# A change to a kernel

A Trainium2 kernel in Tile. Each change is traced through the code before it is run; then its result is given, and at the end why.

## The inputs

From the reference program:

~~~python
D_MODEL = 1024
BATCH = 1
SEQ = 256
DEPTH = 2
CHUNK = 128
N_SGU_GROUPS = 8
SGU_WIDTH = D_MODEL
SGU_GROUP = SGU_WIDTH // N_SGU_GROUPS
DIFF_HEAD_DIM = 64
N_DIFF_HEADS = D_MODEL // (2 * DIFF_HEAD_DIM)
DIFF_QK_WIDTH = N_DIFF_HEADS * 2 * DIFF_HEAD_DIM
DIFF_V_WIDTH = N_DIFF_HEADS * 2 * DIFF_HEAD_DIM
Q_BLOCK = 128
ROPE_THETA = 10000.0
N_BRANCH = 2
IN_WIDTH = 2 * SGU_WIDTH + 2 * DIFF_QK_WIDTH + DIFF_V_WIDTH + N_BRANCH * D_MODEL
SPLITS = [SGU_WIDTH, 2 * SGU_WIDTH, 2 * SGU_WIDTH + DIFF_QK_WIDTH,
          2 * SGU_WIDTH + 2 * DIFF_QK_WIDTH,
          2 * SGU_WIDTH + 2 * DIFF_QK_WIDTH + DIFF_V_WIDTH]
D_FF = 2816
ALPHA = (2.0 * DEPTH) ** 0.25
BETA = (8.0 * DEPTH) ** -0.25
LN_EPS = 1e-5
DEPTH_2 = 1
GRID_W = 64
CTX_LEN = 256
NA_HEADS = 8
NA_HEAD_DIM = 64
NA_WIN_ROWS = 8
NA_WIN_COLS = 16
GLA_HEADS = 4
GLA_DK = 64
GLA_DV = 128
GLA_GATE_RANK = 16
GLA_GATE_TAU = 16.0
GLA_LOG_ALPHA_MIN = -1.0
GLA_CHUNK = 64
N_MOD = 6
NORM_EPS = 1e-6
def setup_inputs(seed=0):
    out = dict(first_inputs(seed))
    for name, value in second_inputs(seed + 1).items():
        if name != "x":
            out[name + "_2"] = value
    return out
def setup_inputs(seed=0):
    import zlib
    import numpy as np
    out = dict(_drawn_inputs(seed))
    spreads = {}
    factors = {'gate_b': 8.0,
     'sgu_ln_g': 8.0,
     'sgu_ln_b': 8.0,
     'sgu_b': 8.0,
     'lam': 3.629,
     'diff_ln_g': 8.0,
     'b_mod_2': 2.829,
     'norm1_g_2': 5.413,
     'norm2_g_2': 3.695,
     'na_q_norm_g_2': 8.0,
     'na_k_norm_g_2': 8.0,
     'na_rpb_2': 8.0,
     'gla_norm_g_2': 8.0}
    for name, (base, spread) in spreads.items():
        noise = np.random.default_rng([zlib.crc32(name.encode()), seed]).standard_normal(out[name].shape)
        drawn = base * np.exp(spread * noise) if base else spread * noise
        out[name] = __import__('jax').numpy.asarray(drawn.astype(out[name].dtype))
    for name, factor in factors.items():
        out[name] = (out[name] * factor).astype(out[name].dtype)
    return out
~~~

## The kernel

This version passes the check below. Parts that the changes do not touch are left out, as marked.

~~~python
import math
from contextlib import ExitStack
import numpy as np
import concourse.bass as bass
import concourse.tile as tile
from concourse import mybir
from concourse._compat import with_exitstack
F32 = mybir.dt.float32
F32R = mybir.dt.float32r
BF16 = mybir.dt.bfloat16
I32 = mybir.dt.int32
AF = mybir.ActivationFunctionType
ALU = mybir.AluOpType
AX = mybir.AxisListType
PSUM = bass.MemoryType.PSUM
D = 1024
DEPTH = 2
D_FF = 2816
ALPHA = (2.0 * DEPTH) ** 0.25
LN_EPS = 1e-5
B2 = 2.5
MV = 0.3
MA = 0.1
MP = 0.2
HB = 5
BL = 0.6
NSLOT = 8
NRAW = 4
P = 128
def lam_init(layer):
    return 0.8 - 0.6 * math.exp(-0.3 * layer)
def block512(src, idx, c0, pieces=None, nk=8):
    pieces = pieces or [(src, c0, 512)]
    return [[(idx, 2 * i + j, pieces) for j in range(2)] for i in range(nk // 2)]
def rows1024(src, idx, k):
    return [(idx, k, [(src, 0, 512)]), (idx, k, [(src, 512, 512)])]
class Group:
    tiles = (0, 1)
    def __init__(self, name, slots, entries, first, last, parts=1):
        self.name, self.slots, self.entries = name, slots, entries
        self.first, self.last, self.parts = first, last, parts
def pair(name, blocks, parts=1):
    slots, entries = [], []
    for b, bl in enumerate(blocks):
        for s in bl:
            slots.append(s)
            entries.append([(s[0][1], b), (s[1][1], b)])
    return Group(name, slots, entries, True, True, parts)
def ffn_groups(ix, w1="ffn_w1", w3="ffn_w3", w2="ffn_w2"):
    out = []
    for j in range(5):
        out.append(pair("gu", [block512(w1, ix, 512 * j), block512(w3, ix, 512 * j)], 1 if j == 0 else 2))
    out.append(pair("gu5", [block512(None, ix, 0, [(w1, 2560, 256), (w3, 2560, 256)])]))
    cuts = [0, 4, 8, 14, 22]
    for a, b in zip(cuts, cuts[1:]):
        out.append(Group("w2", [rows1024(w2, ix, k) for k in range(a, b)],
                         [[(k, 0), (k, 1)] for k in range(a, b)], a == 0, b == 22))
    return out
def wide(name, src, ix, c0, parts=2):
    return pair(name, [block512(src, ix, c0), block512(src, ix, c0 + 512)], parts)
def mixer_groups(l):
    i = (l,)
    return [
        wide("q", "w_in", i, 2048, 1), wide("k", "w_in", i, 3072), wide("val", "w_in", i, 4096),
        wide("u", "w_in", i, 0), wide("v", "w_in", i, 1024),
        wide("gate0", "w_in", i, 5120), wide("wbA", "w_branch", (l, 0), 0),
        wide("gate1", "w_in", i, 6144), wide("wbB", "w_branch", (l, 1), 0, 1),
        wide("wout", "w_out", i, 0, 1),
    ]
def second_groups():
    i = (0,)
    w = "w_in_2"
    def tall(name, src):
        return Group(name, [rows1024(src, i, k) for k in range(4)], [[(k, 0), (k, 1)] for k in range(4)], True, True)
    out = [
# ... lines 76 to 83 left out
        g.tiles = (2, 3, 0, 1)
    return out
def stages():
    out = []
    for l in range(DEPTH):
        out += [("ffn", l, 0, ffn_groups((l, 0))), ("mixer", l, 0, mixer_groups(l)),
                ("ffn", l, 1, ffn_groups((l, 1)))]
    out += [("second", 0, 0, second_groups()),
            ("ffn2", 0, 0, ffn_groups((0,), "w_ffn_gate_2", "w_ffn_up_2", "w_ffn_down_2"))]
    return out
def pack_weights(inputs, groups):
    slots = [s for g in groups for s in g.slots]
    out = np.empty((len(slots), P, 1024), np.float32)
    for n, s in enumerate(slots):
        for j, (idx, k, pieces) in enumerate(s):
            c = 512 * j
            for src, c0, w in pieces:
                out[n, :, c:c + w] = inputs[src][idx][k * P:(k + 1) * P, c0:c0 + w]
                c += w
    return out
# ... lines 104 to 117 left out
    same = j // 64 == i // 64
# ... lines 119 to 123 left out
def bias_layout(rpb):
    q, k = np.arange(256)[:, None], np.arange(256)[None, :]
    cq, ck = q % 64, k % 64
    start = np.clip(cq - 8, 0, 48)
    inside = (ck >= start) & (ck < start + 16)
    b = rpb[:, k // 64 - q // 64 + 7, np.clip(ck - cq, -15, 15) + 15]
    b = np.where(inside[None], b, np.float32(-1e30))
    return np.ascontiguousarray(b.reshape(2, 4, 2, P, 256).transpose(2, 0, 3, 1, 4))
KINDS = {AF.Silu: "silu", AF.Gelu: "gelu", AF.Exp: "exp", AF.Tanh: "exp", AF.Ln: "ln"}
class Emitter:
    def __init__(self, nc):
        self.nc = nc
        self.now = 0.0
        self.dve_t = 0.0
        self.act_t = 0.0
        self.dma_t = 0.0
        self.held = 0
        self.tasks = []
        self.table = None
        self.current = None
        self.locks = {}
        self.fill = None
    def _n(self, ap):
        n = 1
        for d in ap.shape[1:]:
            n *= d
        return n
    def V(self, fn, out, n=None):
        n = n if n is not None else self._n(out)
        self.dve_t = max(self.dve_t, self.now) + 0.08 + n / 960.0
        fn()
        return self.dve_t + MV
    def tt(self, out, a, b, op):
        return self.V(lambda: self.nc.vector.tensor_tensor(out=out, in0=a, in1=b, op=op), out)
    def stt(self, out, a, s, b, op0, op1, accum=None):
        kw = {"accum_out": accum} if accum is not None else {}
        return self.V(lambda: self.nc.vector.scalar_tensor_tensor(
            out=out, in0=a, scalar=s, in1=b, op0=op0, op1=op1, **kw), out)
    def ts(self, out, a, s1, op0, s2=None, op1=None):
        kw = {"op1": op1} if op1 is not None else {}
        return self.V(lambda: self.nc.vector.tensor_scalar(
            out=out, in0=a, scalar1=s1, scalar2=s2, op0=op0, **kw), out)
    def vcopy(self, out, a):
        return self.V(lambda: self.nc.vector.tensor_copy(out, a), out)
    def A(self, out, a, func, **kw):
        n = self._n(out)
        kind = KINDS.get(func)
        if kind and kind != self.table:
            self.act_t = max(self.act_t, self.now) + 1.3
            self.table = kind
        self.act_t = max(self.act_t, self.now) + 0.2 + n / 1200.0
        self.nc.scalar.activation(out=out, in_=a, func=func, **kw)
        return self.act_t + MA
    def acopy(self, out, a):
        n = self._n(out)
        self.act_t = max(self.act_t, self.now) + 0.2 + n / 1200.0
        self.nc.scalar.copy(out=out, in_=a)
        return self.act_t + MA
    def mm(self, out, lhsT, rhs, start, stop, passes=1):
        n = self._n(out)
        self.now += (max(n, 64) / 2400.0 + 0.0025) * passes
        self.nc.tensor.matmul(out, lhsT=lhsT, rhs=rhs, start=start, stop=stop)
        return self.now + MP
    def transpose(self, out, a, ident):
        self.now += 0.11
        self.nc.tensor.transpose(out, a, ident)
        return self.now + MP
    def spawn(self, gen):
        self.tasks.append([0.0, gen])
    def _ready(self, w):
        return w() if callable(w) else w <= self.now
    def par(self, *gens):
        left = [len(gens)]
        def run(g):
            yield from g
            left[0] -= 1
        at = next((i + 1 for i, task in enumerate(self.tasks) if task is self.current), len(self.tasks))
        self.tasks[at:at] = [[0.0, run(g)] for g in gens]
        yield lambda: left[0] == 0
# ... lines 203 to 215 left out
    def step(self):
        self.run_tasks()
        if self.fill:
            self.fill()
    def wait(self, cond, what=""):
        n = 0
        while not cond():
            self.step()
            if cond():
                return
            self.now += 0.2
            n += 1
            assert n < 5000, ("stuck", what)
    def drain(self):
        self.wait(lambda: not self.tasks, "drain")
    def lock(self, name, items):
        self.locks[name] = [(0.0, i) for i in items]
    def _free(self, name):
        return [f for f in self.locks[name] if f[0] <= self.now]
    def _take(self, name):
        f = min(self._free(name), key=lambda f: f[0])
        self.locks[name].remove(f)
        return f[1]
    def acquire(self, name):
        yield lambda: bool(self._free(name))
        return self._take(name)
    def acquire2(self, name):
        yield lambda: len(self._free(name)) >= 2
        return self._take(name), self._take(name)
    def release(self, name, item, at=0.0):
        self.locks[name].append((at, item))
@with_exitstack
def block_kernel(ctx, tc, ins, out, nstages=None):
    nc = tc.nc
    ctx.enter_context(tc.manual_schedule())
    E = Emitter(nc)
    sb = ctx.enter_context(tc.tile_pool(name="sb", bufs=1))
    pp = ctx.enter_context(tc.tile_pool(name="pp", bufs=1, space=PSUM))
    uid = [0]
    def T(shape, dt=F32, tag=None):
        uid[0] += 1
        nm = f"t{uid[0]}"
        return sb.tile(shape, dt, name=nm, tag=tag or nm)
# ... lines 259 to 265 left out
    S = {"dma": 0, "split": 0, "use": 0, "step": 0}
# ... lines 267 to 276 left out
    def load_next():
        n = S["dma"]
        nc.sync.dma_start(out=raw[n % NRAW], in_=ins["w"][n])
        E.dma_t = max(E.dma_t, E.now) + 1.46
        raw_at[n] = E.dma_t + 2.0
        S["dma"] += 1
# ... lines 283 to 286 left out
        hi, lo = slot[:2]
        r = raw[n % NRAW]
        E.act_t = max(E.act_t, raw_at[n])
        e = E.acopy(hi, r)
        E.dve_t = max(E.dve_t, e)
# ... lines 292 to 295 left out
    def consumed(n):
        slot = held.pop(n)
        if slot[2] is not None and extra[slot[2]] == "retiring":
            extra[slot[2]] = "gone"
        else:
            free.append(slot)
    def join(key, hi, lo):
        assert extra.get(key, "gone") == "gone"
        extra[key] = "in"
        free.append((hi, lo, key))
    def retire(*keys):
        for key in keys:
            if extra.get(key, "gone") == "in":
                mine = [s for s in free if s[2] == key]
                if mine:
                    free.remove(mine[0])
                extra[key] = "gone" if mine else "retiring"
    def gone(key):
        return extra.get(key, "gone") == "gone"
    def can_split():
        return S["split"] < nslots and bool(free)
    def fill():
        while can_split() and raw_at[S["split"]] < E.now + 0.5:
            ahead = (first_step[S["split"]] - S["step"]) * 1.29
            lim = B2 if ahead < HB else (BL if E.held == 0 else 0.0)
            if max(E.dve_t, E.act_t) >= E.now + lim:
                break
            split_next()
    E.fill = fill
    mm = [pp.tile([P, 2, 512], F32, name=f"mm{t}") for t in range(2)]
    mmfree = [True, True]
    E.lock("tr", [pp.tile([P, 512], F32, name=f"tr{i}") for i in range(2)])
    sm_tile = pp.tile([P, 2, 512], F32, name="sm")
    E.lock("sm", [sm_tile])
    ident = T([P, P])
    nc.scalar.dma_start(out=ident, in_=ins["ident"])
    identb = T([P, P], BF16)
    maskb = T([P, P], BF16)
    nc.gpsimd.memset(maskb, 0.0)
    nc.gpsimd.affine_select(out=maskb, in_=maskb, pattern=[[-1, P]], compare_op=ALU.is_ge, fill=-1e30,
                            base=0, channel_multiplier=1)
    def bload(dst, src1d, n=D):
        nc.gpsimd.dma_start(out=dst, in_=src1d.unsqueeze(0).to_broadcast([P, n]))
    inv = T([P, 1])
    nc.gpsimd.memset(inv, -1.0 / D)
    x = [T([P, D]) for _ in range(2)]
    xT = [(T([P, 8, P], F32R), T([P, 8, P], F32R)) for _ in range(2)]
    xready = [0, 0]
    xhalf = [set(), set()]
# ... lines 345 to 348 left out
    def tab_task(*srcs, wait=0.0):
        d = {}
        def go():
            yield E.now + wait
            for i, src in enumerate(srcs):
                d[i] = yield from E.acquire("tab")
                bload(d[i], src)
        E.spawn(go())
        return d
    def tab_done(d, *which):
        for i in which:
            E.release("tab", d[i])
    def big(i, shape, dt=F32):
        assert gone(f"big{i}")
        return T(shape, dt, tag=f"big{i}")
    def join_big(*which):
        for i in which:
            a = big(i, [P, 2, 1024], F32R)
            join(f"big{i}", a[:, 0], a[:, 1])
    def join_h2(j):
        join(f"h2_{j}", T([P, 1024], F32R, f"h2_{2 * j}"), T([P, 1024], F32R, f"h2_{2 * j + 1}"))
    def rsqrt(v, y, t, eps, scale=None):
        one_col = v.shape[-1] == 1
        def square():
            if one_col:
                E.stt(t, y, y, v, ALU.mult, ALU.mult)
            else:
                E.tt(t, y, y, ALU.mult)
                E.tt(t, t, v, ALU.mult)
        if scale is None:
            E.ts(v, v, eps, ALU.add)
        else:
            E.ts(v, v, scale, ALU.mult, eps, ALU.add)
        E.ts(t.bitcast(I32), v.bitcast(I32), 1, ALU.logical_shift_right)
        E.ts(y.bitcast(I32), t.bitcast(I32), -1, ALU.mult, -553440320, ALU.add)
        square()
        E.stt(y, t, 1.66063108, y, ALU.subtract, ALU.mult)
        square()
        E.stt(t, t, -2.25160819, t, ALU.add, ALU.mult)
        E.stt(y, t, 2.28137177, y, ALU.add, ALU.mult)
        E.dve_t += 1.0
        return E.dve_t + 0.1
    def transpose4(src, hi, lo, w=4, scale=None):
        tr = yield from E.acquire("tr")
        for i in range(w):
            e = E.transpose(tr[:, i * P:(i + 1) * P], src[:, i * P:(i + 1) * P], ident)
        yield e
        trv = tr[:, :w * P].rearrange("p (k n) -> p k n", n=P)
        if scale is None:
            E.acopy(hi, trv)
        else:
            E.A(hi, trv, AF.Identity, scale=scale)
        yield E.act_t - 0.2
        if scale is None:
            e = E.tt(lo, trv, hi.bitcast(F32), ALU.subtract)
        else:
            e = E.stt(lo, trv, scale, hi.bitcast(F32), ALU.mult, ALU.subtract)
        E.release("tr", tr, e)
        return e
    def layernorm(y, dst, g, b, s, junk):
        halves = [slice(512 * h, 512 * h + 512) for h in range(2)]
        e = E.stt(s[:, 2:3], s[:, 0:1], s[:, 1:2], inv, ALU.add, ALU.mult)
        E.dve_t += 0.1
        yield e
        E.A(junk, y, AF.Square, bias=s[:, 2:3], accum_out=s[:, 3:4])
        e = E.act_t
        for c in halves:
            E.stt(y[:, c], y[:, c], s[:, 2:3], g[:, c], ALU.add, ALU.mult)
        yield e
        rsqrt(s[:, 3:4], s[:, 4:5], s[:, 5:6], LN_EPS, 1.0 / D)
        return [E.stt(dst[:, c], y[:, c], s[:, 4:5], b[:, c], ALU.mult, ALU.add) for c in halves]
    def residual_ln(t, tg, ti, final, after=None):
# ... lines 421 to 428 left out
        mmfree[t] = True
        ends = yield from layernorm(y, x[t], g, b, s, x[t])
        def half(h, e):
            c = slice(512 * h, 512 * h + 512)
            k = slice(4 * h, 4 * h + 4)
            yield e
            if final:
                nc.scalar.dma_start(out=out[0, t * P:(t + 1) * P, c], in_=x[t][:, c])
            elif after is None:
                yield from transpose4(x[t][:, c], xT[t][0][:, k], xT[t][1][:, k])
                xdone(t, h)
        yield from E.par(*[half(h, e) for h, e in enumerate(ends)])
        E.held -= 1
        E.release("tmp", y)
        E.release("stat", s)
        if t == 1:
            tab_done(tg, ti, ti + 1)
        if after is not None:
            yield from after(t)
    def merge_half(t, h, y, e, flags):
        yield e
        k = slice(4 * h, 4 * h + 4)
        yield from transpose4(y[:, 512 * h:512 * h + 512], xT[t][0][:, k], xT[t][1][:, k], scale=0.5)
        flags["m"][t] = 8 if flags["m"][t] else 4
    def xdone(t, h):
        xhalf[t].add(h)
        xready[t] = 8 if len(xhalf[t]) == 2 else 4 if 0 in xhalf[t] else 0
    def xreset(t):
        xhalf[t].clear()
        xready[t] = 0
    def run_group(g, lhs, ready, evac, width=None, mark=None):
        tiles = g.tiles
# ... lines 461 to 507 left out
    def xT_lhs(t):
        return [lambda k: xT[t][0][:, k], lambda k: xT[t][1][:, k]]
    def x_ready(t):
        return xready[t]
    def ffn(groups, scale, tail, joins=True):
        hT = [None] * 6
        E.lock("half", [T([P, 512], tag=f"hx{i}") for i in range(4)])
# ... lines 515 to 534 left out
        def h_lhs(t):
            n = slice(t * P, t * P + P)
            return [lambda k: hT[k // 4][:, 0, k % 4, n], lambda k: hT[k // 4][:, 1, k % 4, n]]
# ... lines 538 to 544 left out
                def ev(t):
                    xreset(t)
                    return tail(t)
# ... lines 548 to 576 left out
    def mixer(l, groups, final=False, before_second=False):
        E.lock("ex", [T([P, 2, 256], tag=f"hx{i}") for i in range(3)])
        qT = big(0, [P, 2, 8, P])
        kT = big(1, [P, 8, 256])
        M = {}
        def lazy(i):
            yield lambda: gone(f"big{i}")
            if i not in M:
                M[i] = big(i, [P, 2, D])
            return M[i]
        th0 = [T([P, D], tag=f"b5{c}") for c in "ab"]
        hT2 = []
        F = {n: [0, 0] for n in ("q", "k", "val", "ha", "hb", "m", "o", "hbgo", "sgu")}
# ... lines 590 to 626 left out
        def evac_val(t):
            val = yield from lazy(2)
            for h in range(2):
                e = E.acopy(val[:, t, 512 * h:512 * h + 512], mm[t][:, h])
            mmfree[t] = True
            yield e
            F["val"][t] = 1
        heads = [(t, h) for t in range(2) for h in range(8)]
        ss = [None, None]
        def att_worker():
            while heads:
                t, h = heads.pop(0)
                yield lambda: F["q"][t] and all(F["k"][:t + 1]) and all(F["val"][:t + 1])
                if h == 0:
                    ss[t] = yield from E.acquire("stat")
                nk = P * (t + 1)
                s = yield from E.acquire("sm")
                for m in range(2):
                    r = slice(64 * m, 64 * m + 64)
                    E.mm(s[:, m, :nk], qT[r, t, h], kT[r, h, :nk], True, False, 4)
                for m in range(2):
                    e = E.mm(s[:, m, nk - P:nk], identb, maskb, False, True)
                yield e
                z = yield from E.acquire("zs")
                e = E.V(lambda: nc.vector.tensor_reduce(out=z[:, 0:2], in_=s[:, :, :nk], axis=AX.X, op=ALU.max,
                                                        negate=True), None, 2 * nk)
                yield e
                ex = yield from E.acquire("ex")
                for m in range(2):
                    e = E.A(ex[:, m, :nk], s[:, m, :nk], AF.Exp, bias=z[:, m:m + 1], accum_out=z[:, 2 + m:3 + m])
                E.release("sm", s, e)
                yield e
                E.V(lambda: nc.vector.reciprocal(out=z[:, 4:6], in_=z[:, 2:4]), None, 2)
                E.ts(ex[:, 1, :nk], ex[:, 1, :nk], z[:, 5:6], ALU.mult, neglam[:, l:l + 1], ALU.mult)
                e = E.stt(ex[:, 0, :nk], ex[:, 0, :nk], z[:, 4:5], ex[:, 1, :nk], ALU.mult, ALU.add)
                E.release("zs", z)
                yield e
# ... lines 664 to 695 left out
        def evac_u(t):
            u = yield from lazy(4)
            for h in range(2):
                e = E.A(u[:, t, 512 * h:512 * h + 512], mm[t][:, h], AF.Gelu)
            mmfree[t] = True
            yield e
# ... lines 702 to 738 left out
        def evac_gate(i, t):
            dst = th0[t] if i == 0 else M[4][:, t]
            yield lambda: 2 + i in tg
            for h in range(2):
                c = slice(512 * h, 512 * h + 512)
                e = E.tt(dst[:, c], mm[t][:, h], tg[2 + i][:, c], ALU.add)
                yield e
                E.A(dst[:, c], dst[:, c], AF.Tanh, scale=0.5)
            mmfree[t] = True
            if t == 1:
                tab_done(tg, 2 + i)
        def evac_a(t):
            F["hbgo"][t] = 1
            for h in range(2):
                c = slice(512 * h, 512 * h + 512)
                e = E.stt(th0[t][:, c], th0[t][:, c], 1.0, mm[t][:, h], ALU.add, ALU.mult)
            mmfree[t] = True
            yield e
        def evac_b(t):
            y = yield from E.acquire("tmp")
            for h in range(2):
                c = slice(512 * h, 512 * h + 512)
                E.stt(y[:, c], M[4][:, t, c], 1.0, mm[t][:, h], ALU.add, ALU.mult)
                e = E.tt(y[:, c], y[:, c], th0[t][:, c], ALU.add)
            mmfree[t] = True
            E.held += 1
            yield from E.par(*[merge_half(t, h, y, e - 0.6 + 0.6 * h, F) for h in range(2)])
            E.held -= 1
            E.release("tmp", y)
        def evac_out(t):
            xreset(t)
            yield from residual_ln(t, tg, 4, final)
        def h2_lhs(t):
            return [lambda k: hT2[t][0][:, k], lambda k: hT2[t][1][:, k]]
# ... lines 773 to 780 left out
        def last_joins():
            yield lambda: F["m"] == [8, 8]
            join_big(3, 4)
            if not before_second:
                join_h2(0)
                join_h2(1)
        E.spawn(last_joins())
        for gr in groups:
# ... lines 789 to 795 left out
            else:
                run_group(gr, xT_lhs, x_ready, ev[gr.name])
    modv = T([P, 64])
    gains = T([P, 3, 8])
    bmod = T([P, 48])
    ng = T([P, 2, 8])
    qkg = T([P, 3])
    wlr = (T([P, 8, 32], F32R), T([P, 8, 32], F32R))
    zl = T([P, P])
    lrT = T([64, P])
    one = T([P, 1])
    B = {}
    def mod_stage(i):
        first = {0: 0, 2: 16, 3: 32}[i]
        w = T([P, D], tag="b5b")
        vec = [T([P, D], tag="sguw")]
        if i == 0:
            nc.gpsimd.dma_start(out=bmod, in_=ins["bmod"])
            nc.gpsimd.dma_start(out=ng, in_=ins["ng"])
            nc.gpsimd.dma_start(out=qkg, in_=ins["qkg"])
            nc.gpsimd.memset(zl, 0.0)
            nc.gpsimd.memset(zl[:, 32:33], 1.0)
            nc.gpsimd.memset(one, 1.0)
        def go():
            yield E.now + (10.0 if i else 40.0)
            if i == 0:
                vec.append((yield from E.acquire("tab")))
            for v, a in enumerate(vec):
                bload(a, ins["cc"][v])
            yield E.now + 8.0
            for a in vec:
                E.A(a, a, AF.Silu)
            for n in range(16):
                nc.gpsimd.dma_start(out=w, in_=ins["wmodT"][first + n])
                yield E.now + 8.0
                if i == 0:
                    y = yield from E.acquire("tmp")
                    E.stt(y, w, 1.0, vec[1], ALU.mult, ALU.mult, accum=modv[:, 48 + n:49 + n])
                    E.release("tmp", y)
                E.stt(w, w, 1.0, vec[0], ALU.mult, ALU.mult, accum=modv[:, first + n:first + n + 1])
            if i == 0:
                E.release("tab", vec[1])
        E.spawn(go())
    def mod_chain(src, hi, lo, gain, shift, done, hold=0):
        E.held += hold
        xn = yield from E.acquire("tmp")
        s = yield from E.acquire("stat")
        e = E.A(xn, src, AF.Square, accum_out=s[:, 0:1])
        yield e
        rsqrt(s[:, 0:1], s[:, 1:2], s[:, 2:3], 1e-6, 1.0 / D)
        ends = [E.ts(xn[:, 512 * h:512 * h + 512], src[:, 512 * h:512 * h + 512], s[:, 1:2], ALU.mult)
                for h in range(2)]
        def half(h):
            c = slice(512 * h, 512 * h + 512)
            yield ends[h]
            tr = yield from E.acquire("tr")
            for i in range(4):
                e = E.transpose(tr[:, i * P:(i + 1) * P], xn[:, 512 * h + i * P:512 * h + (i + 1) * P], ident)
            yield e
            for i in range(4):
                k = 4 * h + i
                E.A(hi[:, k], tr[:, i * P:(i + 1) * P], AF.Identity, scale=gain[:, k:k + 1], bias=shift[:, k:k + 1])
            yield E.act_t - 0.2
            for i in range(4):
                k = 4 * h + i
                E.ts(xn[:, k * P:(k + 1) * P], tr[:, i * P:(i + 1) * P], gain[:, k:k + 1], ALU.mult,
                     shift[:, k:k + 1], ALU.add)
            e = E.tt(lo[:, 4 * h:4 * h + 4], xn[:, c].rearrange("p (k n) -> p k n", n=P),
                     hi[:, 4 * h:4 * h + 4].bitcast(F32), ALU.subtract)
            E.release("tr", tr, e)
            done(h)
        yield from E.par(half(0), half(1))
        E.held -= hold
        E.release("tmp", xn)
        E.release("stat", s)
    hcready = [0, 0]
    def second_prologue():
# ... lines 873 to 876 left out
        B["chunk"] = T([P, 2])
        nc.gpsimd.dma_start(out=B["tri"], in_=ins["tri"])
        nc.gpsimd.dma_start(out=B["rope2"], in_=ins["rope2"].rearrange("(t p) a c -> p t a c", p=P))
        nc.gpsimd.dma_start(out=B["chunk"], in_=ins["chunk"])
        def go():
            yield E.now + 10.0
            E.tt(modv[:, 0:48], modv[:, 0:48], bmod, ALU.add)
            E.tt(modv[:, 48:64], modv[:, 48:64], bmod[:, 0:16], ALU.add)
            for j, c in enumerate((8, 56, 32)):
                E.stt(gains[:, j], modv[:, c:c + 8], 1.0, ng[:, j // 2], ALU.add, ALU.mult)
            E.ts(qkg[:, 0:1], qkg[:, 0:1], 0.125, ALU.mult)
            E.ts(qkg[:, 2:3], qkg[:, 2:3], 0.5, ALU.mult)
            y = yield from E.acquire("tmp")
            for j in range(2):
                nc.gpsimd.dma_start(out=y, in_=ins["ctx"][0, j * P:(j + 1) * P])
                yield E.now + 6.0
                def done(h, j=j):
                    hcready[j] += 4
                yield from mod_chain(y, hc[j][0], hc[j][1], gains[:, 1], modv[:, 48:56], done)
            nc.gpsimd.dma_start(out=y[:, 0:256], in_=ins["wlr"].rearrange("p k c -> p (k c)"))
            yield E.now + 6.0
            yv = y[:, 0:256].rearrange("p (k c) -> p k c", c=32)
            e = E.acopy(wlr[0], yv)
            yield e
            e = E.tt(wlr[1], yv, wlr[0].bitcast(F32), ALU.subtract)
            E.release("tmp", y)
            yield e
            B["wlr"] = 1
        E.spawn(go())
        def after(t):
            def done(h):
                xdone(t, h)
            yield from mod_chain(x[t], xT[t][0], xT[t][1], gains[:, 0], modv[:, 0:8], done)
        return after
    def second(groups, final):
        hc, tri, rope2, chunk = B["hc"], B["tri"], B["rope2"], B["chunk"]
        smt = sm_tile
        E.release("tr", smt[:, 0])
        E.release("tr", smt[:, 1])
        E.lock("half", [T([P, 512], tag=f"hx{i}") for i in range(4)])
        kT = big(0, [P, 4, 512])
        vna = big(1, [P, 4, 512])
        qo = big(2, [P, 2048])
        qT = qo[:, 0:1024].rearrange("p (g n) -> p g n", n=256)
        ona = qo[:, 1024:2048].rearrange("p (t n) -> p t n", n=512)
        wab = ona[0:33, 0]
# ... lines 923 to 930 left out
        N = {n: [0] * 4 for n in ("la", "z", "g", "k", "q", "o", "ogla", "ona", "m")}
        G = {"ctx": 0, "hc": 0, "lr": 0, "u": 0, "scan": 0, "att": 0, "bm": {}}
        nc.gpsimd.dma_start(out=wab, in_=ins["wab"])
        def h_lhs(i):
            tl = xT[i] if i < 2 else hc[i - 2]
            return [lambda k: tl[0][:, k], lambda k: tl[1][:, k]]
        def h_ready(i):
            return xready[i] if i < 2 else hcready[i - 2]
# ... lines 939 to 964 left out
        def lr_task(i):
            yield lambda: h_ready(i) == 8 and "wlr" in B
            b = yield from E.acquire("tr")
            tl = xT[i] if i < 2 else hc[i - 2]
            for k in range(8):
                for j, (xi, wi) in enumerate(((0, 0), (0, 1), (1, 0))):
                    e = E.mm(b[:, 0:32], tl[xi][:, k], wlr[wi][:, k], k == 0 and j == 0, k == 7 and j == 2)
            yield e
            yield from E.acquire("zl")
            e = E.acopy(zl[:, 0:32], b[:, 0:32])
            yield e
            e = E.transpose(b[:, P:2 * P], zl, ident)
            yield e
            e = E.acopy(lrT[0:33], b[0:33, P:2 * P])
            yield e
            e = E.mm(b, lrT[0:33], wab, True, True, 4)
            E.release("zl", 0)
            yield e
            e = E.acopy(la[:, i], b)
            E.release("tr", b, e)
            yield e
            N["z"][i] = 1
            G["lr"] += 1
        def gate_task(i):
            yield lambda: N["z"][i] and N["z"][i + 1]
            y = yield from E.acquire("tmp")
            z = la[:, i:i + 2].rearrange("p t n -> p (t n)")
            E.A(y, z, AF.Abs)
            E.A(y, y, AF.Exp, scale=-1.0)
            e = E.A(y, y, AF.Ln, bias=one)
            yield e
            E.stt(z, z, 0.0, y, ALU.min, ALU.subtract)
            e = E.ts(z, z, 1.0 / 16.0, ALU.mult, -1.0, ALU.max)
            E.release("tmp", y)
            yield e
            N["la"][i] = N["la"][i + 1] = 1
        E.lock("zl", [0])
        def evac_g(i):
            ps = mm[i % 2]
            e = E.acopy(vg[:, i], ps[:, 1])
            if i >= 2:
                e = E.acopy(kc[:, i - 2], ps[:, 0, 0:256])
            else:
                b = yield from E.acquire("half")
                x3 = ps[:, 0].rearrange("p (g c) -> p g c", c=64)
                x5 = ps[:, 0].rearrange("p (g a s d) -> p g a s d", a=2, s=2, d=16)
                b5 = b.rearrange("p (g a s d) -> p g a s d", a=2, s=2, d=16)
                C = rope2[:, i, 0].unsqueeze(1).to_broadcast([P, 8, 64])
                Sn = rope2[:, i, 1].rearrange("p (a s d) -> p a s d", a=2, s=2)
                E.tt(kq[:, i].rearrange("p (g c) -> p g c", c=64), x3, C, ALU.mult)
                for s in range(2):
                    E.tt(b5[:, :, :, s], x5[:, :, :, 1 - s],
                         Sn[:, :, s].unsqueeze(1).to_broadcast([P, 8, 2, 16]), ALU.mult)
                e = E.tt(kq[:, i], kq[:, i], b, ALU.add)
                E.release("half", b)
            mmfree[i % 2] = True
            yield e
            N["g"][i] = 1
        def dirs(a):
            return a.rearrange("p (r h d) -> p r h d", r=2, d=64)
        def heads_of(a):
            return a.rearrange("p (h r d) -> p h r d", r=2, d=64)
# ... lines 1027 to 1169 left out
        def gla_out():
# ... lines 1171 to 1205 left out
            E.release("stat", s)
        def norm_heads(ps, gain, dst):
            sq = yield from E.acquire("half")
            kn = yield from E.acquire("half")
# ... lines 1210 to 1219 left out
            return e, kn, gain, dst
        def norm_out(e, kn, gain, dst):
            yield e
            tr = yield from E.acquire("tr")
            for i in range(4):
                e = E.transpose(tr[:, i * P:(i + 1) * P], kn[:, i * P:(i + 1) * P], ident)
            yield e
            E.release("half", kn)
            e = E.A(dst, tr.rearrange("p (g n) -> p g n", n=P), AF.Identity, scale=gain)
            E.release("tr", tr, e)
            yield e
        def evac_kv(i):
            ps = mm[i % 2]
            E.acopy(vna[:, i], ps[:, 1])
            r = yield from norm_heads(ps[:, 0], qkg[:, 1:2], kT[:, :, i * P:(i + 1) * P])
            mmfree[i % 2] = True
            yield from norm_out(*r)
            N["k"][i] = 1
        def evac_qo(t):
            ps = mm[t]
            yield lambda: G["ctx"]
            e = E.A(sil[:, t], ps[:, 1], AF.Tanh, scale=0.5)
            r = yield from norm_heads(ps[:, 0], qkg[:, 0:1], qT[:, :, t * P:(t + 1) * P])
            E.stt(sil[:, t], sil[:, t], 1.0, ps[:, 1], ALU.add, ALU.mult)
            mmfree[t] = True
            yield from norm_out(*r)
            N["q"][t] = 1
# ... lines 1247 to 1284 left out
        def na_out():
            yield lambda: N["o"][0] == 8 and N["o"][1] == 8
            on = big(0, [P, 2, 2, 4, P], F32R)
            B["on"] = on
            for t in range(2):
                yield from transpose4(ona[:, t], on[:, 0, t], on[:, 1, t])
                N["ona"][t] = 4
        def evac_ma(t):
            yield lambda: G["scan"]
            B["tha", t] = T([P, D], tag=f"b5{'ab'[t]}")
            for h in range(2):
                e = E.A(B["tha", t][:, 512 * h:512 * h + 512], mm[t][:, h], AF.Tanh, scale=0.5)
            mmfree[t] = True
            yield e
        def evac_mb(t):
            yield lambda: G["att"]
            B["thb", t] = T([P, D], tag=f"h2_{t}")
            for h in range(2):
                e = E.A(B["thb", t][:, 512 * h:512 * h + 512], mm[t][:, h], AF.Tanh, scale=0.5)
            mmfree[t] = True
            yield e
        def evac_brg(t):
            d = B["thb", t]
            for h in range(2):
                c = slice(512 * h, 512 * h + 512)
                e = E.stt(d[:, c], d[:, c], 1.0, mm[t][:, h], ALU.add, ALU.mult)
            mmfree[t] = True
            yield e
        def evac_brn(t):
            y = yield from E.acquire("tmp")
            d = B["thb", t]
            for h in range(2):
                c = slice(512 * h, 512 * h + 512)
                E.stt(y[:, c], B["tha", t][:, c], 1.0, mm[t][:, h], ALU.add, ALU.mult)
                e = E.tt(y[:, c], y[:, c], d[:, c], ALU.add)
            mmfree[t] = True
            E.held += 1
            yield from E.par(*[merge_half(t, h, y, e - 0.6 + 0.6 * h, N) for h in range(2)])
            E.held -= 1
            E.release("tmp", y)
        def residual_gate(t, i, last):
            yield lambda: 4 + i in tabd
            y = yield from E.acquire("tmp")
            for h in range(2):
                c = slice(512 * h, 512 * h + 512)
                E.tt(y[:, c], mm[t][:, h], tabd[4 + i][:, c], ALU.mult)
                e = E.tt(x[t][:, c], x[t][:, c], y[:, c], ALU.add)
                if last:
                    yield e
                    nc.scalar.dma_start(out=out[0, t * P:(t + 1) * P, c], in_=x[t][:, c])
            mmfree[t] = True
            E.release("tmp", y)
        def evac_out(t):
            xreset(t)
            yield from residual_gate(t, 0, final)
            def done(h):
                xdone(t, h)
            yield from mod_chain(x[t], xT[t][0], xT[t][1], gains[:, 2], modv[:, 24:32], done, 1)
        def o_lhs(n):
            def lhs(t):
                return [lambda k: B[n][:, 0, t, k], lambda k: B[n][:, 1, t, k]]
            return lhs
        def last_joins():
            yield lambda: N["m"][:2] == [8, 8]
            join_big(3, 4)
            join_h2(1)
# ... lines 1351 to 1390 left out
    def first_xT(t):
        yield (3.5, 9.0)[t]
        for h in range(2):
            yield from transpose4(x[t][:, 512 * h:512 * h + 512], xT[t][0][:, 4 * h:4 * h + 4],
                                  xT[t][1][:, 4 * h:4 * h + 4])
            xdone(t, h)
# ... lines 1397 to 1401 left out
        final = i == len(st) - 1
# ... lines 1403 to 1420 left out
def prepare(inputs, st):
# ... lines 1422 to 1433 left out
    a["qkg"] = c(np.stack([np.tile(inputs["na_q_norm_g_2"][0], 2), np.tile(inputs["na_k_norm_g_2"][0], 2),
# ... lines 1435 to 1443 left out
def kernel(**inputs):
# ... lines 1445 to 1449 left out
    ins = {k: nc.dram_tensor(f"in_{k}", v.shape, mybir.dt.from_np(v.dtype), kind="ExternalInput").ap()
           for k, v in arrays.items()}
    out = nc.dram_tensor("out_x", (1, 256, D), F32, kind="ExternalOutput").ap()
# ... lines 1453 to 1457 left out
~~~

## The check

Each version is built for the chip and then run in the instruction-level simulator with its race detector on. The run must end, and the outputs must be finite and agree with the reference within bounds. A version can fail by a data race, a semaphore race, a deadlock, NaN or inf, wrong values, a read of memory that it has not written, or a refusal by the build. The simulator fills memory that was never written with NaN and refuses most reads of bytes that still belong to an earlier tile. Tile gives a tile its slot at its first write; tiles of one tag take their slots in the order in which the code first writes them, while other ready work may be reordered; a deadlock over slots is found when the kernel is built. The race detector takes semaphore waits and drains, with what follows from them, as order. Queue order serves between TensorE's matmuls and transposes, except in the row-tile case below; on another engine it does not order a compute instruction's write after an earlier compute instruction's read, whatever the distance. It also counts as data races, when nothing orders them, two engines on one PSUM bank and 32-partition quadrant, reads included; two matmuls from different row tiles of one tiling mode into one bank and quadrant; and two Pool instructions in which different Q7 cores both read or both write the same 16 partitions, the cores being counted from each operand's start partition. A wait on an engine's compute instruction covers its earlier compute instructions. Most reads of SBUF or PSUM bytes last written under another tensor's name are refused, padding included.

## Change 1, to the kernel above

~~~diff
--- before.py
+++ after.py
@@ -18,12 +18,15 @@
 D_FF = 2816
 ALPHA = (2.0 * DEPTH) ** 0.25
 LN_EPS = 1e-5
-B2 = 2.5
+B2 = 3
 MV = 0.3
 MA = 0.1
 MP = 0.2
+AS = 0.06
+AB = 0.1
+HC = 0
 HB = 5
-BL = 0.6
+BL = 0.9
 NSLOT = 8
 NRAW = 4
 P = 128
@@ -41,10 +44,13 @@
         self.first, self.last, self.parts = first, last, parts
 def pair(name, blocks, parts=1):
     slots, entries = [], []
-    for b, bl in enumerate(blocks):
-        for s in bl:
-            slots.append(s)
-            entries.append([(s[0][1], b), (s[1][1], b)])
+    order = [(b, i) for b in range(len(blocks)) for i in range(len(blocks[b]))]
+    if parts == 1:
+        order.sort(key=lambda o: o[1] // 2)
+    for b, i in order:
+        s = blocks[b][i]
+        slots.append(s)
+        entries.append([(s[0][1], b), (s[1][1], b)])
     return Group(name, slots, entries, True, True, parts)
 def ffn_groups(ix, w1="ffn_w1", w3="ffn_w3", w2="ffn_w2"):
     out = []
@@ -165,23 +171,25 @@
             out=out, in0=a, scalar1=s1, scalar2=s2, op0=op0, **kw), out)
     def vcopy(self, out, a):
         return self.V(lambda: self.nc.vector.tensor_copy(out, a), out)
+    def act_cost(self, out, a, kw):
+        more = sum(k == "accum_out" or not isinstance(v, (int, float)) for k, v in kw.items())
+        return (AS if a.space == PSUM else AB) + 0.093 * more + self._n(out) / 1200.0
     def A(self, out, a, func, **kw):
-        n = self._n(out)
         kind = KINDS.get(func)
         if kind and kind != self.table:
             self.act_t = max(self.act_t, self.now) + 1.3
             self.table = kind
-        self.act_t = max(self.act_t, self.now) + 0.2 + n / 1200.0
+        self.act_t = max(self.act_t, self.now) + self.act_cost(out, a, kw)
         self.nc.scalar.activation(out=out, in_=a, func=func, **kw)
         return self.act_t + MA
     def acopy(self, out, a):
-        n = self._n(out)
-        self.act_t = max(self.act_t, self.now) + 0.2 + n / 1200.0
+        self.act_t = max(self.act_t, self.now) + self.act_cost(out, a, {})
         self.nc.scalar.copy(out=out, in_=a)
         return self.act_t + MA
     def mm(self, out, lhsT, rhs, start, stop, passes=1):
         n = self._n(out)
-        self.now += (max(n, 64) / 2400.0 + 0.0025) * passes
+        load = self._n(lhsT) / 1200.0
+        self.now += 2 * max(n / 1200.0, load) + 0.004 if passes == 4 else max(n / 2400.0, load) + 0.0025
         self.nc.tensor.matmul(out, lhsT=lhsT, rhs=rhs, start=start, stop=stop)
         return self.now + MP
     def transpose(self, out, a, ident):
@@ -325,14 +333,14 @@
     mm = [pp.tile([P, 2, 512], F32, name=f"mm{t}") for t in range(2)]
     mmfree = [True, True]
     E.lock("tr", [pp.tile([P, 512], F32, name=f"tr{i}") for i in range(2)])
-    sm_tile = pp.tile([P, 2, 512], F32, name="sm")
-    E.lock("sm", [sm_tile])
+    sm_tiles = [pp.tile([P, 512], F32, name=f"sm{i}") for i in range(2)]
+    E.lock("sm", [a.rearrange("p (m n) -> p m n", m=2) for a in sm_tiles])
     ident = T([P, P])
     nc.scalar.dma_start(out=ident, in_=ins["ident"])
     identb = T([P, P], BF16)
-    maskb = T([P, P], BF16)
+    maskb = T([P, 2, P], BF16)
     nc.gpsimd.memset(maskb, 0.0)
-    nc.gpsimd.affine_select(out=maskb, in_=maskb, pattern=[[-1, P]], compare_op=ALU.is_ge, fill=-1e30,
+    nc.gpsimd.affine_select(out=maskb, in_=maskb, pattern=[[0, 2], [-1, P]], compare_op=ALU.is_ge, fill=-1e30,
                             base=0, channel_multiplier=1)
     def bload(dst, src1d, n=D):
         nc.gpsimd.dma_start(out=dst, in_=src1d.unsqueeze(0).to_broadcast([P, n]))
@@ -367,7 +375,7 @@
             join(f"big{i}", a[:, 0], a[:, 1])
     def join_h2(j):
         join(f"h2_{j}", T([P, 1024], F32R, f"h2_{2 * j}"), T([P, 1024], F32R, f"h2_{2 * j + 1}"))
-    def rsqrt(v, y, t, eps, scale=None):
+    def rsqrt(v, y, t, eps, scale=None, plus=None):
         one_col = v.shape[-1] == 1
         def square():
             if one_col:
@@ -375,8 +383,8 @@
             else:
                 E.tt(t, y, y, ALU.mult)
                 E.tt(t, t, v, ALU.mult)
-        if scale is None:
-            E.ts(v, v, eps, ALU.add)
+        if plus is not None:
+            E.stt(v, v, eps, plus, ALU.add, ALU.add)
         else:
             E.ts(v, v, scale, ALU.mult, eps, ALU.add)
         E.ts(t.bitcast(I32), v.bitcast(I32), 1, ALU.logical_shift_right)
@@ -435,7 +443,8 @@
             if final:
                 nc.scalar.dma_start(out=out[0, t * P:(t + 1) * P, c], in_=x[t][:, c])
             elif after is None:
-                yield from transpose4(x[t][:, c], xT[t][0][:, k], xT[t][1][:, k])
+                e = yield from transpose4(x[t][:, c], xT[t][0][:, k], xT[t][1][:, k])
+                yield e
                 xdone(t, h)
         yield from E.par(*[half(h, e) for h, e in enumerate(ends)])
         E.held -= 1
@@ -448,7 +457,8 @@
     def merge_half(t, h, y, e, flags):
         yield e
         k = slice(4 * h, 4 * h + 4)
-        yield from transpose4(y[:, 512 * h:512 * h + 512], xT[t][0][:, k], xT[t][1][:, k], scale=0.5)
+        e = yield from transpose4(y[:, 512 * h:512 * h + 512], xT[t][0][:, k], xT[t][1][:, k], scale=0.5)
+        yield e
         flags["m"][t] = 8 if flags["m"][t] else 4
     def xdone(t, h):
         xhalf[t].add(h)
@@ -641,11 +651,14 @@
                     ss[t] = yield from E.acquire("stat")
                 nk = P * (t + 1)
                 s = yield from E.acquire("sm")
+                if t:
+                    for m in range(2):
+                        r = slice(64 * m, 64 * m + 64)
+                        E.mm(s[:, m, :P], qT[r, t, h], kT[r, h, :P], True, True, 4)
+                E.mm(s[:, :, nk - P:nk], identb, maskb, True, False)
                 for m in range(2):
                     r = slice(64 * m, 64 * m + 64)
-                    E.mm(s[:, m, :nk], qT[r, t, h], kT[r, h, :nk], True, False, 4)
-                for m in range(2):
-                    e = E.mm(s[:, m, nk - P:nk], identb, maskb, False, True)
+                    e = E.mm(s[:, m, nk - P:nk], qT[r, t, h], kT[r, h, nk - P:nk], False, m == 1, 4)
                 yield e
                 z = yield from E.acquire("zs")
                 e = E.V(lambda: nc.vector.tensor_reduce(out=z[:, 0:2], in_=s[:, :, :nk], axis=AX.X, op=ALU.max,
@@ -801,7 +814,6 @@
     ng = T([P, 2, 8])
     qkg = T([P, 3])
     wlr = (T([P, 8, 32], F32R), T([P, 8, 32], F32R))
-    zl = T([P, P])
     lrT = T([64, P])
     one = T([P, 1])
     B = {}
@@ -813,8 +825,7 @@
             nc.gpsimd.dma_start(out=bmod, in_=ins["bmod"])
             nc.gpsimd.dma_start(out=ng, in_=ins["ng"])
             nc.gpsimd.dma_start(out=qkg, in_=ins["qkg"])
-            nc.gpsimd.memset(zl, 0.0)
-            nc.gpsimd.memset(zl[:, 32:33], 1.0)
+            nc.gpsimd.memset(lrT[32:33], 1.0)
             nc.gpsimd.memset(one, 1.0)
         def go():
             yield E.now + (10.0 if i else 40.0)
@@ -836,17 +847,21 @@
             if i == 0:
                 E.release("tab", vec[1])
         E.spawn(go())
-    def mod_chain(src, hi, lo, gain, shift, done, hold=0):
+    def mod_chain(src, hi, lo, gain, shift, done, hold=0, ends=(0.0, 0.0)):
         E.held += hold
         xn = yield from E.acquire("tmp")
         s = yield from E.acquire("stat")
-        e = E.A(xn, src, AF.Square, accum_out=s[:, 0:1])
+        for h in range(2):
+            yield ends[h]
+            c = slice(512 * h, 512 * h + 512)
+            e = E.A(xn[:, c], src[:, c], AF.Square, accum_out=s[:, h:h + 1])
         yield e
-        rsqrt(s[:, 0:1], s[:, 1:2], s[:, 2:3], 1e-6, 1.0 / D)
-        ends = [E.ts(xn[:, 512 * h:512 * h + 512], src[:, 512 * h:512 * h + 512], s[:, 1:2], ALU.mult)
+        rsqrt(s[:, 0:1], s[:, 2:3], s[:, 3:4], 1e-6 * D, plus=s[:, 1:2])
+        ends = [E.ts(xn[:, 512 * h:512 * h + 512], src[:, 512 * h:512 * h + 512], s[:, 2:3], ALU.mult)
                 for h in range(2)]
         def half(h):
             c = slice(512 * h, 512 * h + 512)
+            k4 = slice(4 * h, 4 * h + 4)
             yield ends[h]
             tr = yield from E.acquire("tr")
             for i in range(4):
@@ -854,15 +869,14 @@
             yield e
             for i in range(4):
                 k = 4 * h + i
-                E.A(hi[:, k], tr[:, i * P:(i + 1) * P], AF.Identity, scale=gain[:, k:k + 1], bias=shift[:, k:k + 1])
-            yield E.act_t - 0.2
-            for i in range(4):
-                k = 4 * h + i
-                E.ts(xn[:, k * P:(k + 1) * P], tr[:, i * P:(i + 1) * P], gain[:, k:k + 1], ALU.mult,
-                     shift[:, k:k + 1], ALU.add)
-            e = E.tt(lo[:, 4 * h:4 * h + 4], xn[:, c].rearrange("p (k n) -> p k n", n=P),
-                     hi[:, 4 * h:4 * h + 4].bitcast(F32), ALU.subtract)
+                e = E.A(xn[:, k * P:(k + 1) * P], tr[:, i * P:(i + 1) * P], AF.Identity, scale=gain[:, k:k + 1],
+                        bias=shift[:, k:k + 1])
             E.release("tr", tr, e)
+            xv = xn[:, c].rearrange("p (k n) -> p k n", n=P)
+            yield E.act_t - 0.1
+            E.vcopy(hi[:, k4], xv)
+            e = E.tt(lo[:, k4], xv, hi[:, k4].bitcast(F32), ALU.subtract)
+            yield e
             done(h)
         yield from E.par(half(0), half(1))
         E.held -= hold
@@ -884,6 +898,7 @@
             E.tt(modv[:, 48:64], modv[:, 48:64], bmod[:, 0:16], ALU.add)
             for j, c in enumerate((8, 56, 32)):
                 E.stt(gains[:, j], modv[:, c:c + 8], 1.0, ng[:, j // 2], ALU.add, ALU.mult)
+            E.ts(gains, gains, D ** 0.5, ALU.mult)
             E.ts(qkg[:, 0:1], qkg[:, 0:1], 0.125, ALU.mult)
             E.ts(qkg[:, 2:3], qkg[:, 2:3], 0.5, ALU.mult)
             y = yield from E.acquire("tmp")
@@ -910,9 +925,8 @@
         return after
     def second(groups, final):
         hc, tri, rope2, chunk = B["hc"], B["tri"], B["rope2"], B["chunk"]
-        smt = sm_tile
-        E.release("tr", smt[:, 0])
-        E.release("tr", smt[:, 1])
+        for a in sm_tiles:
+            E.release("tr", a)
         E.lock("half", [T([P, 512], tag=f"hx{i}") for i in range(4)])
         kT = big(0, [P, 4, 512])
         vna = big(1, [P, 4, 512])
@@ -968,17 +982,13 @@
             tl = xT[i] if i < 2 else hc[i - 2]
             for k in range(8):
                 for j, (xi, wi) in enumerate(((0, 0), (0, 1), (1, 0))):
-                    e = E.mm(b[:, 0:32], tl[xi][:, k], wlr[wi][:, k], k == 0 and j == 0, k == 7 and j == 2)
-            yield e
-            yield from E.acquire("zl")
-            e = E.acopy(zl[:, 0:32], b[:, 0:32])
-            yield e
-            e = E.transpose(b[:, P:2 * P], zl, ident)
-            yield e
-            e = E.acopy(lrT[0:33], b[0:33, P:2 * P])
+                    e = E.mm(b[0:32, 0:P], wlr[wi][:, k], tl[xi][:, k], k == 0 and j == 0, k == 7 and j == 2)
+            yield e
+            yield from E.acquire("lrT")
+            e = E.acopy(lrT[0:32], b[0:32, 0:P])
             yield e
             e = E.mm(b, lrT[0:33], wab, True, True, 4)
-            E.release("zl", 0)
+            E.release("lrT", 0, e)
             yield e
             e = E.acopy(la[:, i], b)
             E.release("tr", b, e)
@@ -998,7 +1008,7 @@
             E.release("tmp", y)
             yield e
             N["la"][i] = N["la"][i + 1] = 1
-        E.lock("zl", [0])
+        E.lock("lrT", [0])
         def evac_g(i):
             ps = mm[i % 2]
             e = E.acopy(vg[:, i], ps[:, 1])
@@ -1325,6 +1335,7 @@
         def residual_gate(t, i, last):
             yield lambda: 4 + i in tabd
             y = yield from E.acquire("tmp")
+            ends = []
             for h in range(2):
                 c = slice(512 * h, 512 * h + 512)
                 E.tt(y[:, c], mm[t][:, h], tabd[4 + i][:, c], ALU.mult)
@@ -1332,14 +1343,16 @@
                 if last:
                     yield e
                     nc.scalar.dma_start(out=out[0, t * P:(t + 1) * P, c], in_=x[t][:, c])
+                ends.append(e)
             mmfree[t] = True
             E.release("tmp", y)
+            return ends
         def evac_out(t):
             xreset(t)
-            yield from residual_gate(t, 0, final)
+            ends = yield from residual_gate(t, 0, final)
             def done(h):
                 xdone(t, h)
-            yield from mod_chain(x[t], xT[t][0], xT[t][1], gains[:, 2], modv[:, 24:32], done, 1)
+            yield from mod_chain(x[t], xT[t][0], xT[t][1], gains[:, 2], modv[:, 24:32], done, 1, ends)
         def o_lhs(n):
             def lhs(t):
                 return [lambda k: B[n][:, 0, t, k], lambda k: B[n][:, 1, t, k]]
~~~

### Trace

**Step 1. Hunks.**
- Constants: `AS` and `AB` enter the emitter cost model; `B2` and `BL` are limits in `fill`; `HC` is read in no printed line.
- `pair`: for `parts == 1`, slots and entries are sorted by `i // 2`.
- `act_cost`, `A`, `acopy`, `mm`: estimated times; `a.space` is a new attribute read.
- `sm` changes from one `[P, 2, 512]` PSUM tile to two `[P, 512]` tiles, each viewed as `[P, 2, 256]`; `maskb` becomes `[P, 2, P]`.
- `rsqrt`: new `plus`; the `scale is None` branch is removed.
- `residual_ln`, `merge_half`: an extra `yield e`.
- `att_worker`: score matmuls rewritten, touching `s`, `qT`, `kT`, `identb`, `maskb`.
- `zl` removed; `memset(lrT[32:33], 1.0)` added.
- `mod_chain`: two half Squares, new `s` columns, new path for `hi`, `lo`.
- `gains` multiplied by `D ** 0.5`.
- `second`: both `sm_tiles` join lock `tr`.
- `lr_task`: swapped operands, lock `lrT`.
- `residual_gate` returns `ends`; `evac_out` passes them on.

**Step 2. PSUM count.** `mm` is 2 × 2 banks, `tr` 2 banks, `sm0` and `sm1` one bank each. The total is 8 banks, as before.

**Step 3. `pair`.** With two blocks of four slots the sorted order is (0,0), (0,1), (1,0), (1,1), (0,2), (0,3), (1,2), (1,3). Slots and entries are appended in the same loop, so each weight slot keeps its k and its block. Per block, k still rises from 0 to 7. How `run_group` sets start and stop is left out.

**Step 4. Layout of `s`.** Before the change `s[:, m]` was 512 fp32 values, 2 KiB, so m=0 and m=1 each had a bank. Now `a.rearrange("p (m n) -> p m n", m=2)` on a 512-column tile puts m=0 at columns 0–255 (bytes 0–1023) and m=1 at columns 256–511 (bytes 1024–2047) of one bank. The widest `nk` is 256, so the slices fit.

**Step 5. First head, t=0, h=0, nk=128.** The `if t` block is skipped.
- `E.mm(s[:, :, 0:128], identb, maskb, True, False)`: K=128, columns 0–127 and 256–383, 256 columns in all, which matches `maskb` `[P, 2, P]`. It clears the bank's bits and sets them on those columns.
- m=0: `r = slice(0, 64)`; `qT[0:64, 0, 0]` and `kT[0:64, 0, 0:128]` start at partition 0, K=64. The output is columns 0–127, partitions 0–127.
- m=1: `r = slice(64, 128)`; the operands start at partition 64, K=64. The output is columns 256–383, partitions 0–127.

Values: both accumulate onto the mask where bits are set, which gives mask plus scores. That is correct arithmetic.

**Step 6. Are those two matmuls ordered?** The Trainium skill, "TensorE: Matmul & The Clock Gate", states that the tile's row position follows from where `lhsT` and `rhs` start in SBUF. So m=0 is the row tile at 0 and m=1 the row tile at 64, of the same 64-row tiling mode. Both have 128 output partitions, so both write all four quadrants, and by step 4 of the same bank. The Trainium skill, "PSUM — Partial Sum Buffer", states that different row tiles cannot access one bank at the same time, that software must synchronise them, and that such writes into one bank and quadrant raised the collision error or gave wrong sums.

Is there a line between them? The loop is
`for m in range(2): r = ...; e = E.mm(s[:, m, nk - P:nk], qT[r, t, h], kT[r, h, nk - P:nk], False, m == 1, 4)`.
It has no instruction between the two. The `yield e` comes after the loop and only delays the emitter. The two outputs are disjoint columns, so there is no data dependence. Tile gives two TensorE instructions queue order only, and queue order does not serve across row tiles. Both matmuls may share a wait on `qT` or `kT`, which orders them after their producers and not after each other. The earlier version kept them apart only by bank, and that separation is what the hunk removes. The pair is a race on every schedule, at the first head of layer 0.

**Step 7. Heads with t=1, nk=256 (h=0 to h=7).** The `if t` block issues `s[:, 0, :128]` from rows 0–63 and `s[:, 1, :128]` from rows 64–127, back to back into one bank: the same conflict again. On values, the second `start=True` clears the bits of columns 0–127 but not their data, and nothing accumulates there later. The mask matmul then writes columns 128–255 and 384–511 with start, and the two score matmuls add to them. The last head, t=1, h=7, repeats this pattern on whichever `sm` tile is free. Values would be right if the matmuls were ordered.

**Step 8. `maskb`.** `pattern=[[0, 2], [-1, P]]` with `channel_multiplier=1` gives p − j for both copies, so the causal mask is repeated twice. The `memset` covers all 256 columns first, and both Pool instructions start at partition 0 on the same partitions.

**Step 9. `mod_chain`.** `s[:, 0]` and `s[:, 1]` receive the half sums. `rsqrt` forms v = (s0 + 1e-6·1024) + s1, and y = 1/sqrt(1024·(mean + 1e-6)) = rstd/32. `gains` × 32 restores the scale; the shift is added afterwards, unscaled. `s[:, 2:3]` and `s[:, 3:4]` are written by `rsqrt` before being read. The Identity writes `xn[:, k*P:(k+1)*P]` after the transposes have read it, a dependence that Tile tracks on the tile. `tr` is now read only by ScalarE. Then `vcopy` writes `hi`, and `tt` forms `lo` from `xv` and `hi`, all in SBUF from partition 0. Calls to `rsqrt` in `norm_heads` and `gla_out` are left out, so the removed branch cannot be tested there.

**Step 10. `lr_task`.** `lhsT = wlr[wi][:, k]` is `[128, 32]`, the moving operand `[128, 128]`, the output `b[0:32, 0:128]`: the transposed product directly. All 24 matmuls have K=128 and only the first has start. `acopy` writes `lrT[0:32]`; row 32 was set to 1.0 in `mod_stage` at i=0, starting at partition 32. The read `lrT[0:33]` is therefore fully written under the name `lrT`. The final matmul has start and overwrites all 512 columns of `b`. Whether the build accepts an F32R matmul with 32 output partitions, the Trainium skill does not say beyond mentioning the forced column group.

**Step 11. The rest.** `second` releases two single-bank tiles into `tr`, the same shape as `smt[:, 0]` and `smt[:, 1]` had. `ends` holds two times for `mod_chain`; the other callers use the default zeros. The extra `yield e` lines wait on a time, not on a lock. The cost model changes emission order, which the locks and flags govern; `run_tasks` and `split_next` are left out.

**Step 12. Forecast.** The row-tile conflict of step 6 is certain and lies in the first mixer, ahead of all code in `second`. A build refusal over `a.space`, the strided matmul output or the 32-partition F32R matmul is possible but not shown by any printed line. The expected first failure is a PSUM bank conflict between the m=0 and m=1 score matmuls in `att_worker`, reported as a data race.

Verdict before the run: it fails with a data race (chance of passing: 6 in 100).

### Result

The version failed with a data race.

~~~text
PsumBankConflict: PSUM bank conflict (core 0): PE WRITE(sm0_87) and the earlier PE WRITE(sm0_87) both use PSUM bank 6, partitions 0-31, and nothing orders them: the earlier instruction is PE instruction #1172 and engine PE is only synchronized with PE instructions through #1114. PSUM collision: two Tensor Engine matmuls from different row tiles (stationary operands at SBUF partitions 0 and 64, tiling mode 64x128) write the same PSUM bank quadrant (partitions 0-127 and 0-127) without ordering. The PE array runs different row tiles of one tiling mode concurrently; on trn2 this is NRT error 1004 (PSUM_COLLISION) at 4 or more fp32 columns per matmul and silently wrong sums at 1-2 columns.
Prior Instruction I-1842 :  PE Matmult out=[dt.float32@sm0_87_set:[[512, 128], [1, 128]]] in=[dt.float32@t84_1384_set+256:[[2048, 64], [1, 128]], dt.float32@t83_1383_set+128:[[2048, 64], [1, 128]]] start_tensor_calc=False stop_tensor_calc=False tile_size=(64, 128) tile_position=(0, 0) 
Current Instruction I-1843 :  PE Matmult out=[dt.float32@sm0_87_set+256:[[512, 128], [1, 128]]] in=[dt.float32@t84_1384_set+131328:[[2048, 64], [1, 128]], dt.float32@t83_1383_set+131200:[[2048, 64], [1, 128]]] start_tensor_calc=False stop_tensor_calc=True tile_size=(64, 128) tile_position=(64, 0)  update:S[PE_49]+=8
~~~

## Trying a fix

Step 6 found it: `I-1842` and `I-1843` are the m=0 and m=1 score matmuls of one head, tile positions (0, 0) and (64, 0), both in bank 6 of `sm0`, the second 256 columns on. Each row tile needs its own bank; step 7's t=1 pair needs it too, so the two buffers must split by columns.

~~~diff
--- before.py
+++ after.py
@@ -334,6 +334,6 @@
     mmfree = [True, True]
     E.lock("tr", [pp.tile([P, 512], F32, name=f"tr{i}") for i in range(2)])
-    sm_tiles = [pp.tile([P, 512], F32, name=f"sm{i}") for i in range(2)]
-    E.lock("sm", [a.rearrange("p (m n) -> p m n", m=2) for a in sm_tiles])
+    sm_tile = pp.tile([P, 2, 512], F32, name="sm")
+    E.lock("sm", [sm_tile[:, :, 256 * i:256 * i + 256] for i in range(2)])
     ident = T([P, P])
     nc.scalar.dma_start(out=ident, in_=ins["ident"])
@@ -656,8 +656,9 @@
                         r = slice(64 * m, 64 * m + 64)
                         E.mm(s[:, m, :P], qT[r, t, h], kT[r, h, :P], True, True, 4)
-                E.mm(s[:, :, nk - P:nk], identb, maskb, True, False)
+                for m in range(2):
+                    E.mm(s[:, m, nk - P:nk], identb, maskb[:, m], True, False)
                 for m in range(2):
                     r = slice(64 * m, 64 * m + 64)
-                    e = E.mm(s[:, m, nk - P:nk], qT[r, t, h], kT[r, h, nk - P:nk], False, m == 1, 4)
+                    e = E.mm(s[:, m, nk - P:nk], qT[r, t, h], kT[r, h, nk - P:nk], False, True, 4)
                 yield e
                 z = yield from E.acquire("zs")
@@ -926,6 +927,6 @@
     def second(groups, final):
         hc, tri, rope2, chunk = B["hc"], B["tri"], B["rope2"], B["chunk"]
-        for a in sm_tiles:
-            E.release("tr", a)
+        for m in range(2):
+            E.release("tr", sm_tile[:, m])
         E.lock("half", [T([P, 512], tag=f"hx{i}") for i in range(4)])
         kT = big(0, [P, 4, 512])
~~~

Bank m now takes only the row tile at 64·m, for both buffers, and each mask matmul stays in one bank. PSUM stays at eight banks. A head's mask, scores and start flags are emitted without a yield, so another head's start clears only bits of finished sums. The new risk is one head's reads beside another head's accesses in a shared bank, which Tile orders within one tensor. Faults in `lr_task` or `mod_chain` could still have been hidden. Chance of passing: 80 in 100.

The patched version passed the check.

The run confirms separate banks for the score matmuls; the patched version was not run on a chip. It cures the fault, giving up the single mask matmul and some overlap between heads, whose buffers share both banks. "the two buffers must split by columns" is too strong: one two-bank lock item, as before the change, also works. "Each row tile needs its own bank" is too strong as well: a wait between the two matmuls would also serve. "takes only the row tile at 64·m" is false: the K=128 mask matmuls write there too.

## Why change 1 failed

The rule is the one that step 6 takes from the page "PSUM — Partial Sum Buffer": different row tiles of one tiling mode may not write one bank and quadrant unsynchronised. Before the change, the `[P, 2, 512]` tile gave each m its own bank, and that alone protected the pair. The same page reports error 1004 at four or more fp32 columns, and these matmuls write 128, so a chip would be expected to raise that error (not run).

The trace in hindsight. Step 6 decided it, on the layout of step 4. Step 6 names the first head, and the same two matmuls are emitted there; the reported input offsets, 256 for `kT` and 128 for `qT`, give t=0, h=1. Why h=1 was reported first rests on left-out lines, likely on the order in which the workers take the two buffers. The patched version keeps the `if t` block of step 7, whose two outputs now lie in different banks. The build accepted `a.space`, the strided output and the 32-partition F32R matmul, which settles the build doubts of steps 10 and 12. It also built without the `rsqrt` branch that step 9 could not test. The changes of steps 3, 9, 10 and 11 are kept, except that `second` again releases the two halves of one `sm_tile`, and the version with them passed.

To carry over. When a change packs two matmul outputs into one PSUM bank, check the start partitions of their operands: matmuls from different row tiles of one tiling mode need separate banks, separate 32-partition quadrants, or a wait or an explicit drain between them, since disjoint columns and queue order do not protect them.
